# A change to a kernel

A Trainium2 kernel in raw Bass. Each change is traced through the code before it is run; then its result is given, and at the end why.

## The inputs

From the reference program:

~~~python
D_MODEL = 1024
BATCH = 1
SEQ = 512
DEPTH = 1
DEC_BATCH = 1
DEC_SEQ = 32
PAST_LEN = 256
CHUNK = 64
EPS = 1e-6
NEG = -1e30
N_HEADS_A = 16
N_KV_A = 4
GROUP_A = N_HEADS_A // N_KV_A
HEAD_DIM_A = D_MODEL // N_HEADS_A
WINDOW = 128
WIN_CHUNKS = WINDOW // CHUNK
BAND = (WIN_CHUNKS + 1) * CHUNK
N_HEADS_B = 4
DV_B = D_MODEL // N_HEADS_B
DK_B = DV_B // 2
GATE_RANK = 16
GATE_TAU = 16.0
GLA_BLOCK = 16
D_FF = (((8 * D_MODEL + 2) // 3 + 255) // 256) * 256
WA_Q = N_HEADS_A * HEAD_DIM_A
WA_KV = N_KV_A * HEAD_DIM_A
WB_K = N_HEADS_B * DK_B
WB_V = N_HEADS_B * DV_B
SPLIT_SIZES = (WA_Q, WA_KV, WA_KV, WB_K, WB_K, WB_V, WB_V, GATE_RANK, D_MODEL, D_MODEL)
SPLIT_POINTS = tuple(int(v) for v in np.cumsum(SPLIT_SIZES)[:-1])
P_IN = int(sum(SPLIT_SIZES))
kernel_name = "hybrid_swa_sink_gla_stream_step"
_drawn_inputs = setup_inputs
def setup_inputs(seed: int = 0) -> dict:
    key = jax.random.key(seed)
    ks = jax.random.split(key, 20)
    nrm = lambda k, shape, s: jax.random.normal(k, shape, jnp.float32) * s
    L = min(WINDOW, PAST_LEN)
    return {
        "x_prompt": nrm(ks[0], (BATCH, SEQ, D_MODEL), 1.0),
        "x_sample": nrm(ks[1], (DEC_BATCH, DEC_SEQ, D_MODEL), 1.0),
        "cache_swa_k": nrm(ks[2], (DEPTH, DEC_BATCH, L, N_KV_A, HEAD_DIM_A), 1.0),
        "cache_swa_v": nrm(ks[3], (DEPTH, DEC_BATCH, L, N_KV_A, HEAD_DIM_A), 1.0),
        "state_gla": nrm(ks[4], (DEPTH, DEC_BATCH, N_HEADS_B, DK_B, DV_B), 0.5),
        "w_in": nrm(ks[5], (DEPTH, D_MODEL, P_IN), D_MODEL ** -0.5),
        "w_a2": nrm(ks[6], (DEPTH, GATE_RANK, WB_K), GATE_RANK ** -0.5),
        "b_a": nrm(ks[7], (DEPTH, WB_K), 0.1),
        "g_q": 1.0 + nrm(ks[8], (DEPTH, HEAD_DIM_A), 0.02),
        "g_k": 1.0 + nrm(ks[9], (DEPTH, HEAD_DIM_A), 0.02),
        "sinks": nrm(ks[10], (DEPTH, N_HEADS_A), 0.5),
        "g_ob": 1.0 + nrm(ks[11], (DEPTH, DV_B), 0.02),
        "w_out": nrm(ks[12], (DEPTH, D_MODEL, D_MODEL), D_MODEL ** -0.5),
        "g_mix": 1.0 + nrm(ks[13], (DEPTH, D_MODEL), 0.02),
        "g_ffn": 1.0 + nrm(ks[14], (DEPTH, D_MODEL), 0.02),
        "w_gate": nrm(ks[15], (DEPTH, D_MODEL, D_FF), D_MODEL ** -0.5),
        "w_up": nrm(ks[16], (DEPTH, D_MODEL, D_FF), D_MODEL ** -0.5),
        "w_down": nrm(ks[17], (DEPTH, D_FF, D_MODEL), D_FF ** -0.5),
    }
def setup_inputs(seed=0):
    import zlib
    import numpy as np
    out = dict(_drawn_inputs(seed))
    spreads = {}
    factors = {'g_q': 40.533, 'sinks': 200.0, 'g_ob': 8.0, 'g_ffn': 4.048}
    for name, (base, spread) in spreads.items():
        noise = np.random.default_rng([zlib.crc32(name.encode()), seed]).standard_normal(out[name].shape)
        drawn = base * np.exp(spread * noise) if base else spread * noise
        out[name] = __import__('jax').numpy.asarray(drawn.astype(out[name].dtype))
    for name, factor in factors.items():
        out[name] = (out[name] * factor).astype(out[name].dtype)
    return out
~~~

## The kernel

This version passes the check below. Parts that the changes do not touch are left out, as marked.

~~~python
from contextlib import ExitStack
import numpy as np
import concourse.bass as bass
from concourse import mybir
F32 = mybir.dt.float32
F32R = mybir.dt.float32r
I32 = mybir.dt.int32
ALU = mybir.AluOpType
ACT = mybir.ActivationFunctionType
P = 128
D = 1024
SEQ = 512
DEC = 32
T = SEQ + DEC
TH = T // 2
KC = D // P
# ... lines 17 to 20 left out
HEADS_B, DK, DV = 4, 128, 256
# ... lines 22 to 28 left out
RING = 4
AHEAD = RING - 1
LN_EXP, EXP_TANH = "natural_log_exp_and_others", "exp_and_others"
TOK = [(j * P, P) for j in range(SEQ // P)] + [(SEQ, DEC)]
NJ = len(TOK)
SJ = NJ - 1
ROWS_ACT, ROWS_DVE = (0, 2, 4), (1, 3)
SCALE_ACT, SCALE_DVE = (0, 2), (1, 3, 4)
def input_tiles():
# ... lines 38 to 41 left out
    tiles += [("kA", i, [(O_KA + i * P, P)]) for i in range(2)]
    tiles += [("vA", i, [(O_VA + i * P, P)]) for i in range(2)]
    tiles += [("qA", 4 * u + i, [(O_QA + (8 * u + i) * HD, HD), (O_QA + (8 * u + 4 + i) * HD, HD)])
              for u in range(2) for i in range(4)]
    tiles += [("ga", i, [(O_GA + i * P, P)]) for i in range(KC)]
# ... lines 47 to 49 left out
IN_TILES = input_tiles()
N_IN = len(IN_TILES)
TILE_OF = {(kind, i): n for n, (kind, i, _) in enumerate(IN_TILES)}
OUT0 = N_IN
FF_GROUPS = [8, 8, 6]
GU0, DN0 = [], []
_n = OUT0 + KC
# ... lines 57 to 62 left out
USES = [2 if kind in ("vB", "vA", "kA", "qA") else 1 for kind, _, _ in IN_TILES]
# ... lines 64 to 66 left out
    return FF_GROUPS[-1] if n >= DN0[-1] else KC
def uses_before(n):
    return sum(USES[m] for m in range(n % 2, n, 2))
UNITS = [(g, j, par) for g in range(KV_A) for j in range(NJ) for par in range(2)]
NU = len(UNITS)
NB = 4
LAG_T, LAG_V = 3, 4
# ... lines 74 to 79 stand in the diff
def gate_tile(h):
    return 1 + h // 2
GLA_INPUTS = [4 * h + (4 if h else 3) for h in range(HEADS_B)]
GLA_FINISH = [n + (2 if h == HEADS_B - 1 else 1) for h, n in enumerate(GLA_INPUTS)]
def norm_order():
    order = []
    for n in range(N_IN + 1):
        if n >= 1 and IN_TILES[n - 1][0] in ("kA", "qA"):
            order.append(("post", n - 1))
        order += [("gla", h) for h in range(HEADS_B) if n == gla_tile(h, 3)]
    return order
NORMS = norm_order()
def unit_shape(u):
    g, j, par = UNITS[u]
    heads = (4 * g + par, 4 * g + 2 + par)
    lo = P if j == 0 else 0
    hi = P + DEC if j == SJ else 2 * P
    return g, j, par, heads, TOK[j][1], lo, hi
def mixer_program(nc, x_prompt, x_sample, cache_k, cache_v, state, w_in, w_a2, b_a, g_q, g_k, sinks,
                  g_ob, w_out, g_mix, g_ffn, w_gate, w_up, w_down,
                  y_prompt, y_sample, nk_p, nv_p, ns_p, nk_s, nv_s, ns_s):
    with ExitStack() as ctx:
        def sem(name):
            return ctx.enter_context(nc.semaphore(name))
        def tensor(where, name, shape, dt=F32):
            return where.enter_context(nc.sbuf_tensor(name, shape, dt))
        h_hi = tensor(ctx, "h_hi", [P, KC, T], F32R)
        h_lo = tensor(ctx, "h_lo", [P, KC, T], F32R)
        wraw, w_lo = [], []
        for r in range(RING):
            slot = ExitStack()
            wraw.append(tensor(slot, f"wraw{r}", [P, KC, P]))
            slot.close()
# ... lines 113 to 117 left out
        param = tensor(ctx, "param", [P, 24])
        eps = tensor(ctx, "eps", [P, 1])
        one = tensor(ctx, "one", [P, 1])
        sinkb = tensor(ctx, "sinkb", [P, HEADS_A])
        dist = tensor(ctx, "dist", [P, 2 * P])
        sq = tensor(ctx, "sq", [P, 2, T])
        rs = tensor(ctx, "rs", [P, T])
        rt = tensor(ctx, "rt", [P, T])
        rv = tensor(ctx, "rv", [P, T])
# ... lines 127 to 134 stand in the diff
        kout = tensor(mix, "kout", [P, 2, 2 * P])
        gla = ExitStack()
        Sin = tensor(gla, "Sin", [P, HEADS_B, DV])
        wa2 = tensor(gla, "wa2", [RANK, HEADS_B * DK])
        prow = tensor(gla, "prow", [24, P])
        srow = tensor(gla, "srow", [1, HEADS_A])
        kc_tok = tensor(gla, "kc_tok", [P, KV_A * HD])
        cmask = tensor(gla, "cmask", [P, P])
        reset = tensor(gla, "reset", [P, NJ, P + 1])
        lab = tensor(gla, "lab", [P, NJ, P + 1])
        a1T = tensor(gla, "a1T", [RANK, T])
        CB = tensor(gla, "CB", [P, HEADS_B, NJ, P + 1])
        dec = tensor(gla, "dec", [P, 2, NJ])
        att = tensor(gla, "att", [P, NJ, P])
        kot = tensor(gla, "kot", [P, NJ, P])
        S = tensor(gla, "S", [P, 3, DV])
# ... lines 151 to 154 left out
        x32 = tensor(gla, "x32", [P, SEQ])
        x64 = tensor(gla, "x64", [P, SEQ])
        tA = tensor(gla, "tA", [P, NJ * P])
        tB = tensor(gla, "tB", [P, NJ * P])
        tC = tensor(gla, "tC", [P, NJ * P])
        vB = tensor(gla, "vB", [P, 2, NJ, DV])
        Ssmp = tensor(gla, "Ssmp", [P, 2, DV])
        Sfin = tensor(gla, "Sfin", [P, 2, DV])
# ... lines 163 to 169 stand in the diff
        th = tensor(att_mem, "th", [P, 2, T])
        rbu = tensor(att_mem, "rbu", [P, T])
        mx = tensor(att_mem, "mx", [P, NB, 2])
        nm = tensor(att_mem, "nm", [P, NB, 2])
        sd = tensor(att_mem, "sd", [P, NB, 2])
        es = tensor(att_mem, "es", [P, NB, 2])
# ... lines 176 to 181 stand in the diff
        e_lo = tensor(early, "e_lo", [P, EARLY, T], F32R)
        early.close()
        rows = ExitStack()
        ffn_work = ExitStack()
        tensor(rows, "gap_gaT", [P, KC, T])
        x2T = tensor(rows, "x2T", [P, KC, T])
        xtok = tensor(rows, "xtok", [P, NJ, D])
        xTi = tensor(rows, "xTi", [P, 2, T])
        x2g = tensor(rows, "x2g", [P, 2, T])
        rows.close()
# ... lines 192 to 196 left out
        ytok = tensor(ffn_work, "ytok", [P, 2, NJ, P])
        ffn_work.close()
        mix.close()
        f_mem = ExitStack()
        f_hi = tensor(f_mem, "f_hi", [P, KC, T], F32R)
        f_lo = tensor(f_mem, "f_lo", [P, KC, T], F32R)
        f_mem.close()
        G = [ctx.enter_context(nc.psum_tensor(f"G{s}", [P, 2 * 512], F32)) for s in range(2)]
        X = [ctx.enter_context(nc.psum_tensor(f"X{s}", [P, 2 * 512], F32)) for s in range(2)]
        XB = [X[b // 2][:, 512 * (b % 2):512 * (b % 2) + 512] for b in range(4)]
        TURNED = [X[0], X[1], G[1]]
# ... lines 208 to 211 left out
        wload = [sem(f"wload{r}") for r in range(RING)]
        w_split = sem("w_split")
        pool_step = sem("pool_step")
        gemm_done = sem("gemm_done")
        set_free = [sem("set_free0"), sem("set_free1")]
        post_done = sem("post_done")
        in_x = [sem(f"in_x{j}") for j in range(NJ)]
# ... lines 219 to 236 left out
        norm_done = sem("norm_done")
# ... lines 238 to 246 left out
        gla_masked = sem("gla_masked")
        gla_kot = sem("gla_kot")
        gla_upd = sem("gla_upd")
        gla_state = sem("gla_state")
        gla_out = sem("gla_out")
        gla_sq = sem("gla_sq")
# ... lines 253 to 260 stand in the diff
        smax_ok = sem("smax_ok")
        exp_ok = sem("exp_ok")
        prob_ok = sem("prob_ok")
        pt_done = sem("pt_done")
        pt_copied = sem("pt_copied")
        pv_done = sem("pv_done")
        oa_ok = sem("oa_ok")
# ... lines 268 to 290 left out
        def _(sp):
            def load_rows(js):
                for j in js:
                    t0, nt = TOK[j]
                    src = x_sample[0] if j == SJ else x_prompt[0, t0:t0 + nt, :]
                    sp.dma_start(xtok[0:nt, j, :], src).then_inc(in_x[j], 16)
            load_rows(range(NJ))
            def twice(g):
                return g.unsqueeze(1).broadcast_to([1, 2, HD])
            for dst, src in [
# ... lines 301 to 304 left out
                    (prow[G_Q:G_Q + 1, :].rearrange("r (a n) -> r a n", a=2), twice(g_q)),
                    (prow[G_K:G_K + 1, :].rearrange("r (a n) -> r a n", a=2), twice(g_k)),
                    (srow[:, :], sinks)]:
                sp.dma_start(dst, src).then_inc(in_small, 16)
            for n, (_kind, _i, runs) in enumerate(IN_TILES):
                if n == 1:
                    sp.wait_ge(in_small, 16 * N_SMALL)
                    sp.wait_ge(in_x[SJ], 16)
                if n >= RING:
                    sp.wait_ge(gemm_done, n - RING + 1)
                at = 0
                for col, width in runs:
                    src = w_in[0, :, col:col + width].rearrange("(k p) n -> p k n", p=P)
                    sp.dma_start(wraw[n % RING][:, :, at:at + width], src).then_inc(
                        wload[n % RING], 32 // len(runs))
                    at += width
                if n == RING - 1:
                    for dst, src in [(wa2[:, :], w_a2[0]),
                                     (kc_tok[:, :], cache_k[0, 0].rearrange("t h d -> t (h d)")),
                                     (vc[:, :], cache_v[0, 0].rearrange("t h d -> t (h d)")),
                                     (Sin[:, :, :], state[0, 0].rearrange("h k v -> k h v"))]:
                        sp.dma_start(dst, src).then_inc(in_caches, 16)
            def stream(n0, turns, source, kc=KC):
                with sp.Fori(0, turns) as i:
                    for t in range(RING):
                        sp.wait_ge(gemm_done, i * RING + (n0 + t - RING + 1))
                        slot = (n0 + t) % RING
# ... lines 332 to 340 stand in the diff
                stream(GU0[g], 2 * m // RING, lambda i, t: block_of(
                    (w_gate, w_up)[t % 2], 0, KC, i * (2 * P) + (f0 + t // 2) * P))
                stream(DN0[g], KC // RING, lambda i, t: block_of(
                    w_down, f0 * P, m, i * (RING * P) + t * P), kc=m)
                f0 += m
        @block.gpsimd
        def _(pool):
# ... lines 348 to 360 left out
            def low_part(slot, kc=KC):
                pool.tensor_tensor(w_lo[slot][:, 0:kc, :], wraw[slot][:, 0:kc, :],
                                   w_hi[:, slot, 0:kc, :].bitcast(F32), ALU.subtract).then_inc(w_split, 1)
# ... lines 364 to 374 left out
        def _(pe):
            def chunk(slot, ps, kc, last, b_hi, b_lo):
                for b in range(2):
                    cols = slice(b * TH, (b + 1) * TH)
                    o = ps[:, 512 * b:512 * b + TH]
                    pe.matmul(o, w_hi[:, slot, kc, :], b_hi[:, kc, cols], start=(kc == 0), stop=False)
                    pe.matmul(o, w_hi[:, slot, kc, :], b_lo[:, kc, cols], start=False, stop=False)
                    mm = pe.matmul(o, w_lo[slot][:, kc, :], b_hi[:, kc, cols], start=False, stop=(kc == last))
                return mm
# ... lines 384 to 388 left out
            def turn_input(c):
# ... lines 390 to 394 left out
                for j, (t0, nt) in enumerate(TOK):
                    mm = pe.transpose(TURNED[c % 3][:, t0:t0 + nt], xtok[0:nt, j, c * P:(c + 1) * P],
                                      ident[0:nt, 0:nt])
                mm.then_inc(x_turned, 1)
            for c in range(3):
                turn_input(c)
            def gate_logits(h):
# ... lines 402 to 406 left out
                for b in range(2):
                    mm = pe.matmul(X[h % 2][:, 512 * b:512 * b + TH], wa2[:, h * DK:(h + 1) * DK],
                                   a1T[:, b * TH:(b + 1) * TH], start=True, stop=True)
                mm.then_inc(z_done, 1)
            def second_use(n):
                ps = G[n % 2]
                pe.wait_ge(set_free[n % 2], uses_before(n) + 1)
                if IN_TILES[n][0] in ("vB", "vA"):
                    for j, (t0, nt) in enumerate(TOK):
                        mm = pe.transpose(ps[0:nt, j * P:(j + 1) * P], raw[:, n % 2, t0:t0 + nt], ident[:, :])
                else:
                    for b in range(2):
                        mm = pe.matmul(ps[:, 512 * b:512 * b + TH], head_ones[:, :],
                                       sq[:, n % 2, b * TH:(b + 1) * TH], start=True, stop=True)
                mm.then_inc(post_done, 1)
            def gla_scores(h):
# ... lines 423 to 426 left out
                for c in range(NJ - 1):
# ... lines 428 to 434 left out
                    pe.transpose(XB[3][:, k], kT[:, h % 2, k], ident[:, :])
                s = slice(SEQ, T)
                pe.matmul(XB[2][0:DEC, 0:DEC], kL[:, s], qL[:, s], start=True, stop=True)
                pe.transpose(XB[2][0:DEC, P:2 * P], kT[:, h % 2, s], ident[:, :]).then_inc(gla_att, 1)
            def gla_updates(h):
                pe.wait_ge(gla_masked, h + 1)
                pe.wait_ge(gla_kot, h + 1)
                for f in range(2):
                    n = TILE_OF["vB", 2 * h + f]
                    pe.wait_ge(set_free[n % 2], uses_before(n) + 2)
                for c in range(NJ - 1):
                    pe.matmul(XB[c // 2][:, (c % 2) * DV:(c % 2 + 1) * DV], kot[:, c, :],
                              vB[:, h % 2, c, :], start=True, stop=True)
                pe.matmul(XB[3][:, 0:DV], kot[0:DEC, SJ, :], vB[0:DEC, h % 2, SJ, :],
                          start=True, stop=True).then_inc(gla_upd, 1)
            def gla_outputs(h):
                pe.wait_ge(gla_state, h + 1)
                for f in range(2):
                    v = slice(f * P, (f + 1) * P)
                    for c in range(NJ - 1):
                        k = slice(c * P, (c + 1) * P)
                        pe.matmul(XB[2 + f][:, k], vB[:, h % 2, c, v], att[:, c, :], start=True, stop=(c == 0))
                        if c >= 1:
                            pe.matmul(XB[2 + f][:, k], S[:, c - 1, v], qT[:, h % 2, k], start=False, stop=True)
                    pe.matmul(XB[f][:, 0:DEC], vB[0:DEC, h % 2, SJ, v], att[0:DEC, SJ, 0:DEC],
                              start=True, stop=False)
                    mm = pe.matmul(XB[f][:, 0:DEC], Sin[:, h, v], qT[:, h % 2, SEQ:T], start=False, stop=True)
                mm.then_inc(gla_out, 1)
            def gla_squares(h):
                pe.wait_ge(gla_sum, h + 1)
                for b in range(2):
                    mm = pe.matmul(X[0][:, 512 * b:512 * b + TH], ones[:, :],
                                   sq[:, 0, b * TH:(b + 1) * TH], start=True, stop=True)
                mm.then_inc(gla_ssq, 1)
            def keys_out():
                pe.wait_ge(norm_done, NORMS.index(("post", TILE_OF["kA", 1])) + 1)
                pe.wait_ge(gla_norm, HEADS_B)
                for u in range(2):
                    pe.transpose(XB[0][:, u * P:(u + 1) * P], kAT[:, u, SEQ - P:SEQ], ident[:, :])
                    pe.transpose(XB[1][0:DEC, u * P:(u + 1) * P], kAT[:, u, SEQ:T], ident[:, :])
                    mm = pe.transpose(XB[2][:, u * P:(u + 1) * P], kc_tok[:, u * P:(u + 1) * P], ident[:, :])
                mm.then_inc(kt_done, 1)
            def unit_scores(u):
# ... lines 478 to 497 stand in the diff
                pe.wait_ge(prob_ok, u + 1)
                if u >= 1:
                    pe.wait_ge(pt_copied, u)
                for a in range(2):
                    for kt in range(lo // P, 2):
                        nk = min(hi - kt * P, P)
                        c0 = (2 * a + kt) * P
                        mm = pe.transpose(XB[2][0:nk, c0:c0 + nq], prob[0:nq, u % NB, a, kt * P:kt * P + nk],
                                          ident[0:nq, 0:nq])
                mm.then_inc(pt_done, 1)
            def unit_values(u):
                g, j, par, heads, nq, lo, hi = unit_shape(u)
# ... lines 510 to 512 left out
                o = XB[3][par * HD:(par + 1) * HD, 0:2 * P].rearrange("p (a n) -> p a n", a=2)[:, :, 0:nq]
                for kt in range(lo // P, 2):
                    nk = min(hi - kt * P, P)
# ... lines 516 to 519 left out
                    mm = pe.matmul(o, v, probT[0:nk, u % 2, :, kt, 0:nq], start=(kt == lo // P), stop=(kt == 1))
                mm.then_inc(pv_done, 1)
# ... lines 522 to 537 left out
            for u in range(NU + LAG_V):
                n, k = UNIT0 + u // 2, 3 + 4 * (u % 2)
                if u < NU:
# ... lines 541 to 545 left out
            for n in range(N_IN):
# ... lines 547 to 549 left out
                for kc in range(KC):
# ... lines 551 to 554 left out
                    mm = chunk(n % RING, G[n % 2], kc, KC - 1, h_hi, h_lo)
                    if kc == KC - 1:
                        mm.then_inc(gemm_done, 1)
                    for step, args in beside.get((n, kc), ()):
                        step(*args)
            def turn_residual(i):
                if i == 0:
                    for j in range(NJ):
                        pe.wait_ge(in_x[j], 32)
                    pe.wait_ge(oa_ok, NU)
                else:
                    pe.wait_ge(xt_ok, i)
                for j, (t0, nt) in enumerate(TOK):
                    mm = pe.transpose(X[0][:, t0:t0 + nt], xtok[0:nt, j, i * P:(i + 1) * P], ident[0:nt, 0:nt])
                mm.then_inc(xt_done, 1)
            for i in range(KC):
# ... lines 571 to 573 left out
                for kc in range(KC):
# ... lines 575 to 577 left out
                    mm = chunk(n % RING, G[n % 2], kc, KC - 1, m_hi, m_lo)
                    if kc == KC - 1:
                        mm.then_inc(gemm_done, 1)
# ... lines 581 to 584 left out
            def turn_rows(i):
# ... lines 586 to 589 left out
                for j, (t0, nt) in enumerate(TOK):
                    mm = pe.transpose(X[i % 2][0:nt, j * P:(j + 1) * P], x2T[:, i, t0:t0 + nt], ident[:, :])
                mm.then_inc(yt_done, 1)
            for n in range(GU0[0], GU0[0] + RING):
                pe.wait_ge(w_split, n + 1)
                pe.wait_ge(set_free[n % 2], uses_before(n))
                for kc in range(KC):
                    if n == GU0[0]:
                        pe.wait_ge(f_ok, kc + 1)
                    mm = chunk(n % RING, G[n % 2], kc, KC - 1, f_hi, f_lo)
                    if kc == KC - 1:
                        mm.then_inc(gemm_done, 1)
                    if n == GU0[0] and kc == KC - 1:
                        pe.wait_ge(x2_sum, KC)
                        for b in range(2):
                            mm = pe.matmul(X[1][:, 512 * b:512 * b + TH], ones[:, :],
                                           rv[:, b * TH:(b + 1) * TH], start=True, stop=True)
                        mm.then_inc(x2_ssq, 1)
            for g, m in enumerate(FF_GROUPS):
                with pe.Fori(1 if g == 0 else 0, 2 * m // RING) as i:
                    for t in range(RING):
# ... lines 611 to 613 left out
                        for kc in range(KC):
                            mm = chunk(n % RING, G[n % 2], kc, KC - 1, f_hi, f_lo)
                        mm.then_inc(gemm_done, 1)
                before = sum(FF_GROUPS[:g])
                if g < len(FF_GROUPS) - 1:
                    with pe.Fori(0, KC // RING) as i:
                        for t in range(RING):
# ... lines 621 to 623 left out
                            for kc in range(m):
                                if t == 0:
                                    pe.wait_ge(mid_ok, before + kc + 1)
                                mm = chunk(n % RING, G[n % 2], kc, m - 1, h_hi, h_lo)
                            mm.then_inc(gemm_done, 1)
                else:
                    for i in range(KC):
# ... lines 631 to 633 left out
                        for kc in range(m):
                            if i == 0:
                                pe.wait_ge(mid_ok, before + kc + 1)
                            mm = chunk(n % RING, G[n % 2], kc, m - 1, h_hi, h_lo)
                        mm.then_inc(gemm_done, 1)
# ... lines 639 to 642 left out
        def _(act):
            steps = [0]
            def link(ins):
                steps[0] += 1
                ins.then_inc(act_step, 1)
                act.wait_ge(act_step, steps[0])
            def high_part(n, turn=None, kc=KC):
                slot = n % RING
                if turn is None:
                    act.wait_ge(wload[slot], 32 * (n // RING + 1))
                    if n >= RING:
                        act.wait_ge(gemm_done, n - RING + 1)
                else:
                    act.wait_ge(wload[slot], turn * 32 + 32 * (n // RING + 1))
                    act.wait_ge(gemm_done, turn * RING + (n - RING + 1))
                act.activation(w_hi[:, slot, 0:kc, :], wraw[slot][:, 0:kc, :], ACT.Copy).then_inc(hi_done, 1)
# ... lines 659 to 670 left out
            act.activation(rt[:, 0:NJ], rs[:, 0:NJ], ACT.Exp, scale=-0.5).then_inc(r_ok, 1)
# ... lines 672 to 679 left out
            for c in range(KC):
# ... lines 681 to 683 left out
                act.activation(h_hi[:, c, :], TURNED[c % 3][:, 0:T], ACT.Copy,
                               scale=param[:, G_MIX + c:G_MIX + c + 1]).then_inc(h_hi_ok, 1)
            def gate_logs(h):
# ... lines 687 to 689 left out
                act.activation(h2(tB[:, 0:T]), halves(X[h % 2]), ACT.Abs,
                               bias=param[:, B_A + h:B_A + h + 1]).then_inc(z_abs, 1)
# ... lines 692 to 696 left out
            def gla_exps(h, part):
# ... lines 698 to 705 left out
                elif part == 1:
                    act.wait_ge(d_ok, 5 * h + 2)
                    act.activation(tB[:, 0:SEQ], tA[:, 0:SEQ], ACT.Exp, scale=1.0 / TAU).then_inc(e_ok, 1)
                    act.wait_ge(d_ok, 5 * h + 3)
                    act.activation(tC[:, 0:SEQ], tA[:, 0:SEQ], ACT.Exp, scale=1.0 / TAU).then_inc(e_ok, 1)
# ... lines 711 to 716 left out
            def gla_copy_keys(h):
                act.wait_ge(gla_att, h + 1)
                link(act.activation(kot[:, 0:4, :], XB[3].rearrange("p (c n) -> p c n", c=4), ACT.Copy))
                act.activation(kot[0:DEC, SJ, :], XB[2][0:DEC, P:2 * P], ACT.Copy).then_inc(gla_kot, 1)
# ... lines 721 to 729 left out
            def root():
                link(act.activation(rs[:, :], rv[:, :], ACT.Ln))
                act.activation(rt[:, :], rs[:, :], ACT.Exp, scale=-0.5).then_inc(r_ok, 1)
            def free_raw(n):
                last = [m for m in POST_TILES if m < n and m % 2 == n % 2]
                if last and IN_TILES[last[-1]][0] in ("kA", "qA"):
                    act.wait_ge(norm_done, NORMS.index(("post", last[-1])) + 1)
                elif last:
                    act.wait_ge(post_done, POST_TILES.index(last[-1]) + 1)
            def read_out(n):
                kind, i, _ = IN_TILES[n]
                s = n % 2
                ps = halves(G[s])
                act.wait_ge(gemm_done, n + 1)
                if kind == "a1":
                    act.activation(h2(a1T[:, :]), ps[0:RANK], ACT.Copy).then_inc(set_free[s], 1)
                elif kind in ("kB", "qB"):
                    if i >= 2:
                        act.wait_ge(gla_out, i - 1)
                    dst = (kT if kind == "kB" else qT)[:, i % 2, :]
                    act.activation(h2(dst), ps, ACT.Copy,
                                   scale=1.0 if kind == "kB" else float(DK) ** -0.5).then_inc(set_free[s], 1)
                elif kind in ("vB", "vA"):
                    free_raw(n)
                    act.activation(h2(raw[:, s, :]), ps, ACT.Copy).then_inc(set_free[s], 1)
                elif kind in ("kA", "qA"):
# ... lines 756 to 758 left out
                    act.activation(h2(raw[:, s, :]), ps, ACT.Copy).then_inc(set_free[s], 1)
                elif kind == "ga":
# ... lines 761 to 765 left out
                elif kind == "rb":
                    if i >= 1:
                        act.wait_ge(set_free[s], uses_before(n))
                    act.activation(h2(th[:, 0, :]), ps, ACT.Tanh, scale=0.5).then_inc(tanh_ok, 1)
                elif kind == "gb":
                    if i >= 1:
                        act.wait_ge(gb_used, i)
# ... lines 773 to 780 stand in the diff
                act.dma_start(nk_s[0, 0].rearrange("t h d -> t (h d)"), kout[0:DEC, 1, :]).then_inc(out_sem, 16)
                for i in range(2):
                    n = TILE_OF["vA", i]
# ... lines 784 to 789 stand in the diff
                act.dma_start(ns_s[0, 0, h], Ssmp[:, h % 2, :]).then_inc(s_out[h % 2], 16)
            def unit_exp(u):
                g, j, par, heads, nq, lo, hi = unit_shape(u)
                s = u % NB
                act.wait_ge(smax_ok, u + 1)
                for a in range(2):
                    act.activation(prob[0:nq, s, a, lo:hi], prob[0:nq, s, a, lo:hi], ACT.Exp,
                                   bias=nm[0:nq, s, a:a + 1], accum_out=sm[0:nq, s, a:a + 1])
                act.activation(es[0:nq, s, :], sd[0:nq, s, :], ACT.Exp).then_inc(exp_ok, 1)
            def unit_copy(u):
                g, j, par, heads, nq, lo, hi = unit_shape(u)
                act.wait_ge(pt_done, u + 1)
                if u >= 2:
                    act.wait_ge(pv_done, u - 1)
                src = XB[2].rearrange("p (a k n) -> p a k n", a=2, k=2)
                if j < SJ and lo == 0:
                    act.activation(probT[:, u % 2, :, :, :], src, ACT.Copy).then_inc(pt_copied, 1)
                    return
                for kt in range(lo // P, 2):
                    nk = min(hi - kt * P, P)
                    ins = act.activation(probT[0:nk, u % 2, :, kt, 0:nq], src[0:nk, :, kt, 0:nq], ACT.Copy)
                ins.then_inc(pt_copied, 1)
            def slot(u):
                if LAG_T <= u < NU + LAG_T:
                    unit_copy(u - LAG_T)
                if 0 <= u < NU:
                    unit_exp(u)
            def merged_high_part(i):
                act.wait_ge(m_ok, i + 1)
                dst = e_hi if i < EARLY else h_hi
                act.activation(dst[:, i, :], obT[:, i, :], ACT.Copy).then_inc(m_hi_ok, 1)
            for n in range(N_IN):
# ... lines 822 to 824 left out
                if n >= 1 and IN_TILES[n - 1][0] in ("kA", "qA"):
# ... lines 826 to 842 left out
                if n == TILE_OF["ga", 0]:
                    act.preload_act_table_set(EXP_TANH)
                slot(2 * (n - UNIT0))
                if n == N_IN - 1:
# ... lines 847 to 849 left out
                    act.wait_ge(gemm_done, N_IN)
                    for i in range(EARLY, EARLY + 2):
                        merged_high_part(i)
                read_out(n)
                if n == GLA_INPUTS[0]:
                    gla_exps(0, 1)
                if n == GLA_FINISH[-1]:
# ... lines 857 to 862 stand in the diff
                        states_out(h)
                        gla_copy_out(h)
                if n == KEYS_OUT:
                    keys_out()
            for i in range(EARLY + 2, KC):
                merged_high_part(i)
            high_part(N_IN - 1 + AHEAD)
            act.wait_ge(out_sem, 64)
            for i in range(KC):
                n = OUT0 + i
# ... lines 873 to 875 left out
                act.activation(xTi[:, i % 2, :], X[0][:, 0:T], ACT.Copy).then_inc(xt_ok, 1)
# ... lines 877 to 880 left out
                act.activation(f_hi[:, i, :], x2g[:, i % 2, :], ACT.Copy).then_inc(f_hi_ok, 1)
                high_part(n + AHEAD)
            act.preload_act_table_set(LN_EXP)
            act.wait_ge(norm_done, len(NORMS) + 1)
            root()
            act.preload_act_table_set(EXP_TANH)
            def gate_up_turn(n0, i, chunks=lambda n: KC):
                for r in range(2):
# ... lines 889 to 893 left out
                    act.activation(h_hi[:, bass.ds(i * 2 + r, 1), :], fa[:, r:r + 1, :], ACT.Copy)\
# ... lines 895 to 908 left out
            def rows_out(i):
# ... lines 910 to 914 left out
                act.activation(ytok[0:DEC, i % 2, SJ, :], X[i % 2][0:DEC, SEQ:SEQ + P], ACT.Copy).then_inc(y_ok, 1)
# ... lines 916 to 919 left out
                act.dma_start(y_sample[0, :, c], ytok[0:DEC, i % 2, SJ, :]).then_inc(y_out[i % 2], 16)
# ... lines 921 to 929 left out
        def _(dve):
            steps = [0]
            def link(ins):
                steps[0] += 1
                ins.then_inc(dve_step, 1)
                dve.wait_ge(dve_step, steps[0])
            def refine(x, r, t, done=None):
# ... lines 937 to 941 left out
                else:
                    ins.then_inc(done, 1)
            dve.memset(ones[:, :], 1.0).then_inc(const_dve, 1)
            dve.memset(rv[:, 0:NJ], 1.0).then_inc(const_dve, 1)
# ... lines 946 to 963 left out
            dve.tensor_copy(param[:, :], G[0][:, 0:24]).then_inc(param_ok, 1)
            dve.wait_ge(x_root, 1)
            for part in range(2):
                for j in SCALE_DVE:
                    x = xtok[0:TOK[j][1], j, part * D // 2:(part + 1) * D // 2]
                    dve.tensor_scalar(x, x, rt[0:TOK[j][1], j:j + 1], None, ALU.mult).then_inc(x_scaled_dve, 1)
# ... lines 970 to 982 left out
            def gate_sums(h):
# ... lines 984 to 993 left out
                dve.tensor_tensor_scan(CB[:, h, :, :].rearrange("p c n -> p (c n)"),
                                       reset[:, :, :].rearrange("p c n -> p (c n)"),
                                       lab[:, :, :].rearrange("p c n -> p (c n)"), 0.0,
                                       ALU.mult, ALU.add).then_inc(cum_ok, 1)
            def gla_inputs(h, part):
# ... lines 999 to 1005 left out
                def from_boundary(w):
# ... lines 1007 to 1013 left out
                    dve.tensor_tensor(d2, cc[:, :, :, w // 2:w], edge, ALU.subtract).then_inc(d_ok, 1)
                def decayed(w, x, t):
                    x1, x2 = halves_of(w, x[:, :])
                    e1, e2 = halves_of(w, t[:, 0:SEQ])
                    k1, _ = halves_of(w, k[:, 0:SEQ])
                    _, q2 = halves_of(w, q[:, 0:SEQ])
                    dve.tensor_tensor(x1, k1, e1, ALU.mult)
                    link(dve.tensor_tensor(x2, q2, e2, ALU.mult))
                if part == 0:
# ... lines 1023 to 1029 left out
                    dve.tensor_tensor(by(32, tA[:, :].rearrange("p (c n) -> p c n", n=P), NJ), by(32, c, NJ),
                                      mid, ALU.subtract).then_inc(d_ok, 1)
# ... lines 1032 to 1047 left out
                dve.tensor_tensor(x2, halves_of(P, q[:, 0:SEQ])[1], e2, ALU.mult).then_inc(d_ok, 1)
# ... lines 1049 to 1052 left out
                dve.tensor_tensor(q, q, tC[:, 0:T], ALU.mult).then_inc(gla_in, 1)
            def gla_mask(h):
# ... lines 1055 to 1059 left out
                for a in (0, 64):
                    link(dve.tensor_copy(att[a:a + 32, 0:4, a + 32:a + 64], b4(XB[1])[a:a + 32, :, a + 32:a + 64]))
                dve.wait_ge(gla_kot, h + 1)
                dve.tensor_tensor(att[0:DEC, SJ, 0:DEC], XB[2][0:DEC, 0:DEC], cmask[0:DEC, 0:DEC],
                                  ALU.mult).then_inc(gla_masked, 1)
            def gla_states(h):
# ... lines 1066 to 1068 left out
                add = lambda c: XB[c // 2][:, (c % 2) * DV:(c % 2 + 1) * DV]
                link(dve.tensor_copy(S[:, 0, :], add(0)))
                for c in range(1, 4):
                    dst = S[:, c, :] if c < 3 else Sfin[:, h % 2, :]
                    link(dve.scalar_tensor_tensor(out=dst, in0=S[:, c - 1, :], scalar=dec[:, h % 2, c:c + 1],
                                                  in1=add(c), op0=ALU.mult, op1=ALU.add))
                dve.scalar_tensor_tensor(out=Ssmp[:, h % 2, :], in0=Sin[:, h, :], scalar=dec[:, h % 2, SJ:SJ + 1],
                                         in1=XB[3][:, 0:DV], op0=ALU.mult, op1=ALU.add).then_inc(gla_state, 1)
            def mean_square(ps, scale, read):
                dve.tensor_scalar(h2(rv[:, :]), halves(ps), scale, EPS, ALU.mult, ALU.add).then_inc(*read)
# ... lines 1079 to 1081 left out
            def gla_norms(h):
                k = NORMS.index(("gla", h))
# ... lines 1084 to 1087 left out
                refine(rv[:, :], rt[:, :], rs[:, :])
                for f in range(2):
                    o = obT[:, 2 * h + f, :]
                    ins = dve.scalar_tensor_tensor(out=o, in0=o, scalar=param[:, G_OB + f:G_OB + f + 1],
                                                   in1=rt[:, :], op0=ALU.mult, op1=ALU.mult)
                ins.then_inc(norm_done, 1)
            def second_use(n):
                kind, i, _ = IN_TILES[n]
                dve.wait_ge(post_done, POST_TILES.index(n) + 1)
                ps, s = G[n % 2], n % 2
                if kind in ("vB", "vA"):
                    dst = vB[:, (i // 2) % 2] if kind == "vB" else vA
                    f = slice((i % 2) * P, (i % 2) * P + P)
                    link(dve.tensor_copy(dst[:, 0:4, f], ps[:, 0:SEQ].rearrange("p (j n) -> p j n", n=P)))
                    dve.tensor_copy(dst[0:DEC, SJ, f], ps[0:DEC, SEQ:SEQ + P]).then_inc(set_free[s], 1)
                else:
                    mean_square(ps, 1.0 / HD, (set_free[s], 1))
# ... lines 1105 to 1113 stand in the diff
                        dve.wait_ge(s_out[r], 32 * HEADS_B // 2)
                    dve.wait_ge(gla_ssq, HEADS_B)
                hs = slice(2 * pair, 2 * pair + 2)
                for h in range(2 * pair, 2 * pair + 2):
                    slope = float(np.float32(2.0 ** (-8.0 * (h + 1) / HEADS_A)))
                    ins = dve.tensor_scalar(bias[:, h, :], dist[:, :], -slope, None, ALU.mult)
                link(ins)
                dve.memset(bias[0:CHUNK, hs, 2 * P - CHUNK:2 * P], NEG)
                link(dve.memset(bias[CHUNK:P, hs, 0:CHUNK], NEG))
            def unit_max(u):
                g, j, par, heads, nq, lo, hi = unit_shape(u)
                s = u % NB
                dve.wait_ge(qk_done, u + 1)
                if u >= NB:
                    dve.wait_ge(pt_done, u - NB + 1)
                for a, head in enumerate(heads):
                    ins = dve.tensor_tensor_reduce(
                        prob[0:nq, s, a, lo:hi], XB[u % 2][0:nq, a * 2 * P + lo:a * 2 * P + hi],
                        bias[0:nq, head, lo:hi], 1.0, NEG, ALU.add, ALU.max, mx[0:nq, s, a:a + 1])
                link(ins)
                sink = sinkb[0:nq, heads[0]:heads[1] + 1:2]
                link(dve.tensor_tensor(mx[0:nq, s, :], mx[0:nq, s, :], sink, ALU.max))
                link(dve.tensor_scalar(nm[0:nq, s, :], mx[0:nq, s, :], -1.0, None, ALU.mult))
                dve.tensor_tensor(sd[0:nq, s, :], sink, nm[0:nq, s, :], ALU.add).then_inc(smax_ok, 1)
            def unit_scale(u):
                g, j, par, heads, nq, lo, hi = unit_shape(u)
                s = u % NB
                dve.wait_ge(exp_ok, u + 1)
                link(dve.tensor_tensor(den[0:nq, s, :], sm[0:nq, s, :], es[0:nq, s, :], ALU.add))
                link(dve.reciprocal(rd[0:nq, s, :], den[0:nq, s, :]))
                for a in range(2):
                    o = prob[0:nq, s, a, lo:hi]
                    ins = dve.tensor_scalar(o, o, rd[0:nq, s, a:a + 1], 0.5, ALU.mult, ALU.mult)
                ins.then_inc(prob_ok, 1)
            def unit_out(u):
                g, j, par, heads, nq, lo, hi = unit_shape(u)
                dve.wait_ge(pv_done, u + 1)
                for i in (2 * g, 2 * g + 1):
                    n = TILE_OF["ga", i]
                    dve.wait_ge(set_free[n % 2], uses_before(n) + 1)
                r = slice(par * HD, (par + 1) * HD)
                o = gaT[r, 2 * g:2 * g + 2, TOK[j][0]:TOK[j][0] + nq]
                src = XB[3][r, 0:2 * P].rearrange("p (a n) -> p a n", a=2)[:, :, 0:nq]
                dve.scalar_tensor_tensor(out=o, in0=o, scalar=1.0, in1=src, op0=ALU.add, op1=ALU.mult)\
                    .then_inc(oa_ok, 1)
            def slot(u):
                if 1 <= u <= NU:
# ... lines 1161 to 1165 left out
            def gates(n):
                kind, i, _ = IN_TILES[n]
# ... lines 1168 to 1175 left out
                elif kind == "gb":
                    dve.wait_ge(set_free[s], uses_before(n) + 1)
                    dve.scalar_tensor_tensor(out=obT[:, i, :], in0=th[:, 1, :], scalar=1.0, in1=obT[:, i, :],
                                             op0=ALU.add, op1=ALU.mult).then_inc(gb_used, 1)
                    dve.wait_ge(gb_used, i + 1)
            def merge(i):
                dve.wait_ge(oa_ok, 2 * NJ * (i // 2 + 1))
                dve.tensor_tensor(obT[:, i, :], obT[:, i, :], gaT[:, i, :], ALU.add).then_inc(m_ok, 1)
            def merged_low_part(i):
                dve.wait_ge(m_hi_ok, i + 1)
                hi, lo = (e_hi, e_lo) if i < EARLY else (h_hi, h_lo)
                dve.tensor_tensor(lo[:, i, :], obT[:, i, :], hi[:, i, :].bitcast(F32), ALU.subtract)\
                    .then_inc(m_lo_ok, 1)
            merged = 0
            for n in range(N_IN):
# ... lines 1191 to 1208 left out
                slot(2 * (n - UNIT0))
                if n == N_IN - 1:
                    dve.wait_ge(m_ok, 2 * EARLY)
                    for i in range(EARLY):
                        merged_low_part(i)
                    dve.wait_ge(gemm_done, N_IN)
                    for i in range(EARLY, EARLY + 2):
                        merged_low_part(i)
                gates(n)
                slot(2 * (n - UNIT0) + 1)
# ... lines 1219 to 1224 stand in the diff
                        UNIT0 + (2 * NJ * (merged // 2 + 1) - 1 + LAG_V) // 2 <= n:
                    merge(merged)
                    merged += 1
            for i in range(EARLY + 2, KC):
                merged_low_part(i)
            def add_squares(c):
# ... lines 1231 to 1236 left out
            def f_low_part(c):
                dve.wait_ge(f_hi_ok, c + 1)
                dve.tensor_tensor(f_lo[:, c, :], x2g[:, c % 2, :], f_hi[:, c, :].bitcast(F32), ALU.subtract)\
                    .then_inc(f_ok, 1)
            dve.wait_ge(qk_done, NU)
            dve.wait_ge(out_sem, 64)
            for i in range(KC):
                n = OUT0 + i
                dve.wait_ge(gemm_done, n + 1)
# ... lines 1246 to 1251 left out
                dve.tensor_scalar(x2g[:, i % 2, :], x2T[:, i, :], param[:, G_FFN + i:G_FFN + i + 1], None,
                                  ALU.mult).then_inc(f_in, 1)
# ... lines 1254 to 1258 left out
            k = len(NORMS)
            dve.wait_ge(x2_ssq, 1)
            mean_square(X[1], 1.0 / D, (norm_done, 1))
            dve.wait_ge(norm_done, k + 1)
            dve.wait_ge(r_ok, k + 2)
            refine(rv[:, :], rt[:, :], rs[:, :])
            dve.wait_ge(xt_done, KC)
            before = 0
            for g, m in enumerate(FF_GROUPS):
                with dve.Fori(0, m // 2) as i:
                    for r in range(2):
# ... lines 1270 to 1272 left out
                        dve.wait_ge(gemm_done, i * RING + (n + 1))
# ... lines 1274 to 1285 left out
                        dve.wait_ge(gemm_done, i * RING + (n + 2))
# ... lines 1287 to 1291 left out
                        dve.tensor_tensor(h_lo[:, at, :], fa[:, r:r + 1, :], h_hi[:, at, :].bitcast(F32),
                                          ALU.subtract).then_inc(mid_ok, 1)
                before += m
                with dve.Fori(0, KC // RING) as i:
                    for t in range(RING):
                        n = DN0[g] + t
                        dve.wait_ge(gemm_done, i * RING + (n + 1))
# ... lines 1299 to 1304 left out
def kernel(**inputs):
# ... lines 1306 to 1309 left out
    for name in _INS:
        a = np.ascontiguousarray(inputs[name])
        arrays[f"in_{name}_dram"] = a
        args.append(nc.dram_tensor(f"in_{name}_dram", a.shape, mybir.dt.from_np(a.dtype),
                                   kind="ExternalInput").ap())
# ... lines 1315 to 1319 left out
~~~

## The check

Each version is built for the chip and then run in the instruction-level simulator with its race detector on. The run must end, and the outputs must be finite and agree with the reference within bounds. A version can fail by a data race, a semaphore race, a deadlock, NaN or inf, wrong values, a read of memory that it has not written, or a refusal by the build. The simulator fills memory that was never written with NaN and refuses most reads of bytes that still belong to an earlier tile. The race detector takes semaphore waits and drains, with what follows from them, as order. Queue order serves between TensorE's matmuls and transposes, except in the row-tile case below; on another engine it does not order a compute instruction's write after an earlier compute instruction's read, whatever the distance. It also counts as data races, when nothing orders them, two engines on one PSUM bank and 32-partition quadrant, reads included; two matmuls from different row tiles of one tiling mode into one bank and quadrant; and two Pool instructions in which different Q7 cores both read or both write the same 16 partitions, the cores being counted from each operand's start partition. A wait on an engine's compute instruction covers its earlier compute instructions. Most reads of SBUF or PSUM bytes last written under another tensor's name are refused, padding included.

## Change 1, to the kernel above

~~~diff
--- before.py
+++ after.py
@@ -74,6 +74,7 @@
 UNIT0 = TILE_OF["ga", 1]
 EARLY = 3
 KEYS_OUT = TILE_OF["qA", 2]
+KEYS_LOW = TILE_OF["ga", 0]
 BIAS0 = TILE_OF["qA", 1]
 def gla_tile(h, step):
     return 7 + 4 * h + (0, 1, 1, 2)[step]
@@ -127,8 +128,13 @@
         G_MIX, G_FFN, B_A, G_OB, G_Q, G_K = 0, 8, 16, 20, 22, 23
         mix = ExitStack()
         obT = tensor(mix, "obT", [P, KC, T])
-        kAT = tensor(mix, "kAT", [P, 2, T])
-        kcT = tensor(mix, "kcT", [P, 2, P])
+        kA = ExitStack()
+        kAT = tensor(kA, "kAT", [P, 2, T])
+        kA.close()
+        k_lo = tensor(mix, "k_lo", [P, 2, T], F32R)
+        k_hi = tensor(mix, "k_hi", [P, 2, T], F32R)
+        kc_hi = tensor(mix, "kc_hi", [P, 2, P], F32R)
+        kc_lo = tensor(mix, "kc_lo", [P, 2, P], F32R)
         vA = tensor(mix, "vA", [P, NJ, KV_A * HD])
         vc = tensor(mix, "vc", [P, KV_A * HD])
         raw = tensor(mix, "raw", [P, 2, T])
@@ -163,7 +169,7 @@
         gla.close()
         att_mem = ExitStack()
         gaT = tensor(att_mem, "gaT", [P, KC, T])
-        qAT = tensor(att_mem, "qAT", [P, KC, T])
+        q_hi = tensor(att_mem, "q_hi", [P, KC, T], F32R)
         bias = tensor(att_mem, "bias", [P, HEADS_A, 2 * P])
         prob = tensor(att_mem, "prob", [P, NB, 2, 2 * P])
         probT = tensor(att_mem, "probT", [P, 2, 2, 2, P])
@@ -176,6 +182,7 @@
         sm = tensor(att_mem, "sm", [P, NB, 2])
         den = tensor(att_mem, "den", [P, NB, 2])
         rd = tensor(att_mem, "rd", [P, NB, 2])
+        q_lo = tensor(att_mem, "q_lo", [P, KC, T], F32R)
         att_mem.close()
         early = ExitStack()
         e_hi = tensor(early, "e_hi", [P, EARLY, T], F32R)
@@ -253,8 +260,11 @@
         gla_sum = sem("gla_sum")
         gla_ssq = sem("gla_ssq")
         gla_norm = sem("gla_norm")
+        q_normed = sem("q_normed")
+        qk_hi_ok = sem("qk_hi_ok")
         kt_done = sem("kt_done")
         kt_out = sem("kt_out")
+        k_split = sem("k_split")
         out_sem = sem("out_sem")
         s_out = [sem("s_out0"), sem("s_out1")]
         qk_done = sem("qk_done")
@@ -332,9 +342,13 @@
                         sp.dma_start(wraw[slot][:, 0:kc, :], source(i, t)).then_inc(wload[slot], 32)
             def block_of(w, row0, kc, col):
                 return w[0, row0:row0 + kc * P, bass.ds(col, P)].rearrange("(k p) n -> p k n", p=P)
-            stream(OUT0, 1, lambda i, t: block_of(w_out, 0, KC, t * P))
-            sp.wait_ge(pt_done, NU)
-            load_rows(range(NJ))
+            for t in range(RING):
+                if t == RING - 1:
+                    sp.wait_ge(pt_done, NU)
+                    load_rows(range(NJ))
+                sp.wait_ge(gemm_done, OUT0 + t - RING + 1)
+                slot = (OUT0 + t) % RING
+                sp.dma_start(wraw[slot][:, :, :], block_of(w_out, 0, KC, t * P)).then_inc(wload[slot], 32)
             stream(OUT0 + RING, KC // RING - 1, lambda i, t: block_of(w_out, 0, KC, (i + 1) * (RING * P) + t * P))
             f0 = 0
             for g, m in enumerate(FF_GROUPS):
@@ -478,20 +492,24 @@
                 g, j, par, heads, nq, lo, hi = unit_shape(u)
                 if u == 0:
                     pe.wait_ge(kt_out, 1)
+                    pe.wait_ge(k_split, 1)
                     pe.wait_ge(norm_done, len(NORMS))
                 if u >= 2:
                     pe.wait_ge(smax_ok, u - 1)
                 hf = slice((g % 2) * HD, (g % 2) * HD + HD)
                 t0 = TOK[j][0]
                 for a, head in enumerate(heads):
-                    q = qAT[hf, 4 * (g // 2) + head % 4, t0:t0 + nq]
+                    q = (hf, 4 * (g // 2) + head % 4, slice(t0, t0 + nq))
                     o = XB[u % 2][0:nq, a * 2 * P:(a + 1) * 2 * P]
                     if j == SJ:
-                        pe.matmul(o[:, 0:P], q, kcT[hf, g // 2, :], start=True, stop=True)
-                        mm = pe.matmul(o[:, P:P + DEC], q, kAT[hf, g // 2, SEQ:T], start=True, stop=True)
+                        bands = [(o[:, 0:P], kc_hi, kc_lo, (hf, g // 2, slice(0, P))),
+                                 (o[:, P:P + DEC], k_hi, k_lo, (hf, g // 2, slice(SEQ, T)))]
                     else:
-                        mm = pe.matmul(o[:, lo:hi], q, kAT[hf, g // 2, t0 - P + lo:t0 - P + hi],
-                                       start=True, stop=True)
+                        bands = [(o[:, lo:hi], k_hi, k_lo, (hf, g // 2, slice(t0 - P + lo, t0 - P + hi)))]
+                    for ob, b_hi, b_lo, k in bands:
+                        pe.matmul(ob, q_hi[q], b_hi[k], start=True, stop=False)
+                        pe.matmul(ob, q_hi[q], b_lo[k], start=False, stop=False)
+                        mm = pe.matmul(ob, q_lo[q], b_hi[k], start=False, stop=True)
                 mm.then_inc(qk_done, 1)
             def unit_turn(u):
                 g, j, par, heads, nq, lo, hi = unit_shape(u)
@@ -773,8 +791,8 @@
                     act.activation(h2(th[:, 1, :]), ps, ACT.Tanh, scale=0.5).then_inc(set_free[s], 1)
             def keys_out():
                 act.wait_ge(kt_done, 1)
-                link(act.activation(kout[:, 0, :], XB[0][:, 0:2 * P], ACT.Copy))
-                link(act.activation(kcT[:, :, :], XB[2][:, 0:2 * P].rearrange("p (u n) -> p u n", u=2), ACT.Copy))
+                act.activation(kout[:, 0, :], XB[0][:, 0:2 * P], ACT.Copy)
+                act.activation(kc_hi[:, :, :], XB[2][:, 0:2 * P].rearrange("p (u n) -> p u n", u=2), ACT.Copy)
                 act.activation(kout[0:DEC, 1, :], XB[1][0:DEC, 0:2 * P], ACT.Copy).then_inc(kt_out, 1)
                 act.wait_ge(kt_out, 1)
                 act.dma_start(nk_p[0, 0].rearrange("t h d -> t (h d)"), kout[:, 0, :]).then_inc(out_sem, 16)
@@ -784,6 +802,14 @@
                     act.wait_ge(set_free[n % 2], uses_before(n) + 2)
                 act.dma_start(nv_p[0, 0].rearrange("t h d -> t (h d)"), vA[:, SJ - 1, :]).then_inc(out_sem, 16)
                 act.dma_start(nv_s[0, 0].rearrange("t h d -> t (h d)"), vA[0:DEC, SJ, :]).then_inc(out_sem, 16)
+            def split_high(n):
+                kind, i, _ = IN_TILES[n]
+                if kind == "kA":
+                    act.wait_ge(norm_done, NORMS.index(("post", n)) + 1)
+                    act.activation(k_hi[:, i, :], kAT[:, i, :], ACT.Copy).then_inc(qk_hi_ok, 1)
+                else:
+                    act.wait_ge(q_normed, i + 1)
+                    act.activation(q_hi[:, i, :], raw[:, n % 2, :], ACT.Copy).then_inc(qk_hi_ok, 1)
             def states_out(h):
                 act.wait_ge(gla_state, h + 1)
                 act.dma_start(ns_p[0, 0, h], Sfin[:, h % 2, :]).then_inc(s_out[h % 2], 16)
@@ -857,6 +883,8 @@
                     gla_exps(HEADS_B - 1, 2)
                 if n < N_IN - 1:
                     high_part(n + AHEAD)
+                if n >= 1 and IN_TILES[n - 1][0] in ("kA", "qA"):
+                    split_high(n - 1)
                 slot(2 * (n - UNIT0) + 1)
                 for h in range(HEADS_B):
                     if n == gla_tile(h, 2):
@@ -1105,9 +1133,20 @@
                     dve.wait_ge(set_free[s], uses_before(n) + 2)
                     dve.wait_ge(r_ok, NORMS.index(("post", n)) + 2)
                     refine(rv[:, :], rt[:, :], rs[:, :])
-                    dst, g = (kAT, G_K) if kind == "kA" else (qAT, G_Q)
-                    dve.scalar_tensor_tensor(out=dst[:, i, :], in0=raw[:, s, :], scalar=param[:, g:g + 1],
-                                             in1=rt[:, :], op0=ALU.mult, op1=ALU.mult).then_inc(norm_done, 1)
+                    dst, g, done = (kAT[:, i, :], G_K, norm_done) if kind == "kA" else (raw[:, s, :], G_Q, q_normed)
+                    dve.scalar_tensor_tensor(out=dst, in0=raw[:, s, :], scalar=param[:, g:g + 1],
+                                             in1=rt[:, :], op0=ALU.mult, op1=ALU.mult).then_inc(done, 1)
+            def query_low(n):
+                i = IN_TILES[n][1]
+                dve.wait_ge(qk_hi_ok, 2 + i + 1)
+                dve.tensor_tensor(q_lo[:, i, :], raw[:, n % 2, :], q_hi[:, i, :].bitcast(F32), ALU.subtract)\
+                    .then_inc(norm_done, 1)
+            def keys_low():
+                dve.wait_ge(kt_out, 1)
+                dve.tensor_tensor(kc_lo[:, :, :], XB[2][:, 0:2 * P].rearrange("p (u n) -> p u n", u=2),
+                                  kc_hi[:, :, :].bitcast(F32), ALU.subtract)
+                dve.tensor_tensor(k_lo[:, :, :], kAT[:, :, :], k_hi[:, :, :].bitcast(F32), ALU.subtract)\
+                    .then_inc(k_split, 1)
             def biases(pair):
                 if pair == 0:
                     for r in range(2):
@@ -1219,6 +1258,10 @@
                 for h in range(HEADS_B):
                     if n == gla_tile(h, 3):
                         gla_norms(h)
+                if n >= 1 and IN_TILES[n - 1][0] == "qA":
+                    query_low(n - 1)
+                if n == KEYS_LOW:
+                    keys_low()
                 if BIAS0 <= n < BIAS0 + HEADS_A // 2:
                     biases(n - BIAS0)
                 while merged < KC and TILE_OF["gb", merged] <= n and \
~~~

### Trace

1. Hunks in order.
- `KEYS_LOW = TILE_OF["ga", 0]` is a new tile index.
- `kAT` moves into its own stack, closed at once. `k_lo`, `k_hi`, `kc_hi`, `kc_lo` (F32R) replace `kAT` and `kcT` in `mix`.
- `qAT` becomes `q_hi`, at the same place in `att_mem`.
- `q_lo` [P, 8, 544] is added as the last tensor of `att_mem`.
- Semaphores `q_normed`, `qk_hi_ok`, `k_split` are added.
- On SP, `stream(OUT0, 1, ...)` is unrolled, and `pt_done` and `load_rows` now come before its fourth load.
- `unit_scores` issues three F32R matmuls per band.
- `keys_out` on ScalarE loses two links and writes `kc_hi`.
- `split_high` is added on ScalarE. The q normalisation writes `raw` in place, and `query_low` and `keys_low` are added on VectorE.
- The VectorE loop calls `query_low`, then `keys_low`, then `biases`.

2. Tile numbers. `GLA_INPUTS` and `gla_tile` fit one a1 tile and four tiles per head (the exact lines are left out), so kA are 17 and 18, vA 19 and 20, qA 21 to 28, ga from 29. Then `gla_tile(3, 2)` = 7+12+1 = 20, `gla_tile(3, 3)` = 21, `BIAS0` = 22, `KEYS_OUT` = 23, `KEYS_LOW` = 29 and `UNIT0` = 30.

3. Aliasing of `kAT` and `k_lo`: does any read of `kAT` follow the write of `k_lo`? Both are 2·544·4 = 4352 bytes at one address. `kAT` is read by PE in `keys_out`, by `split_high` and by `keys_low`. PE raises `kt_done`, ScalarE waits for it and raises `kt_out`, and `keys_low` opens with `dve.wait_ge(kt_out, 1)`. The `k_hi` writes at n = 18 and 19 are earlier ScalarE work, covered by the same count. The subtract then goes elementwise in place, and `k_lo` is read only after `k_split`. No stale name is met.

4. `XB[2]` is read by ScalarE for `kc_hi` and again by VectorE in `keys_low`. Could the two meet, or a PE write intrude? `kt_out` separates the readers. The next printed PE write there is `unit_turn(0)`, which waits `prob_ok` 1, raised by VectorE in a unit slot after n = 29. The operands are one PSUM and one SBUF input, which VectorE may take.

5. The handshake around `raw`, for tile 21 (slot 1). At n = 22 VectorE normalises into `raw` and raises `q_normed` to 1. ScalarE waits `q_normed` 1, writes `q_hi[:, 0]` and raises `qk_hi_ok` to 3 (two kA, then this). `query_low` waits 2+0+1 = 3, writes `q_lo[:, 0]` and raises `norm_done`. The next writer of slot 1 is `read_out(23)`, whose `free_raw` waits for that `norm_done`. A middle tile, 25, needs `qk_hi_ok` 7; the last, 28, needs 10, and ten increments exist. No gla norm falls between a q normalisation and its `query_low`, so the `NORMS` indices hold. No cycle is seen.

6. The SP reorder: can waiting for `pt_done` NU before load OUT0+3 starve the units? Units need tiles up to `UNIT0 + u // 2` and their gates, all below `OUT0`; loads OUT0 to OUT0+2 are already issued. The fourth is needed by `high_part(n + AHEAD)` at n = OUT0, after all units. This closes.

7. Score matmuls: each band runs `start=True`, then two accumulating, then the next band begins. Groups sharing a bank are not open together, so the clearing of written-bits that the Trainium skill's PSUM page describes harms no partial sum. Operands share partitions `hf`.

8. Space, in bytes per partition.
- Outer tensors: `h_hi` and `h_lo` 34816; `wraw` with `w_lo` over it 16384; `w_hi` 16384; `ident`, `ones` and `head_ones` about 1536; `param`, `eps`, `one` and `sinkb` 168; `dist` 1024; `sq` 4352; `rs`, `rt` and `rv` 6528. Sum 81192.
- `mix`: 17408 + 4352 + 4352 + 1024 + 1024 + 5120 + 1024 + 4352 + 2048 = 40704.
- `att_mem`: 17408 + 17408 + 16384 + 8192 + 4096 + 4352 + 2176 + 7·32 + 17408 = 87648.

The total is 209544, under the about 208 KiB that the Trainium skill's SBUF page gives as usable. It fits by about 3,200, with some declarations left out.

9. What did `q_lo` land on? Its offset inside `att_mem` is 87648 − 17408 = 70240, so it spans 70240 to 87648. The `gla` tensors start at the same base. `Sin` 4096, `wa2` 2048, `prow` 512, `srow` 64, `kc_tok` 1024, `cmask` 512, `reset` 2580, `lab` 2580, `a1T` 2176, `CB` 10320, `dec` 40, `att` 2560, `kot` 2560 and `S` 3072 sum to 34144. Lines 151 to 154 are left out; the names used but not declared elsewhere are `kT`, `qT` (two heads by T) and `kL`, `qL` (indexed to T), 13056 in all, giving 47200. `x32` and `x64` bring 51296, `tA` to `tC` 58976, `vB` 69216. So `Ssmp` is about 69216 to 71264 and `Sfin` 71264 to 73312.

10. So `q_lo[:, 0]`, 70240 to 72416, covers `Ssmp[:, 1]`, `Sfin[:, 0]` and the start of `Sfin[:, 1]`. Those are DMA sources: `act.dma_start(ns_p[0, 0, h], Sfin[:, h % 2, :])` and the `Ssmp` one, for heads 2 and 3, the latter issued at n = 20. Their completion is told by `s_out`.

11. Who waits for `s_out` before the write? `biases(0)` holds `dve.wait_ge(s_out[r], 32 * HEADS_B // 2)`, value 64 on each, covering all four heads. It runs at n = `BIAS0` = 22. The loop calls `query_low(n - 1)` earlier in that same iteration, so `q_lo[:, 0]` is written before the wait.

12. Is there another path? `query_low` waits `qk_hi_ok` 3, a ScalarE instruction. ScalarE issued the DMAs, but issue is not completion; the Trainium skill's DMA page makes the full semaphore count the proof that a transfer is done. No ScalarE wait on `s_out` is printed. Any wait before a reuse of `Sfin[:, h % 2]` could cover only heads 0 and 1. Nothing printed orders the reads for heads 2 and 3 before the write.

13. `q_hi[:, 0]` at 17408 lies on `CB`, and later chunks lie on `att`, `kot` and `S`. Its writer waits `q_normed`, which VectorE raises after `gla_norms(3)` at n = 21, itself behind the PE squares and outputs. That one is ordered.

14. Weighing: the name aliasing, counts, PSUM order and space hold. The one fault is the write of `q_lo[:, 0]` at n = 22 against outgoing state DMAs, with the `s_out` wait standing one call too late. The missing order exists on every schedule, even if the transfer usually ends in time. The residual doubt is the layout in lines 151 to 154 and unseen ScalarE waits. Forecast: the race detector reports a data race between the `Ssmp` or `Sfin` DMA reads and the VectorE write.

Verdict before the run: it fails with a data race (chance of passing: 12 in 100).

### Result

The version failed with a data race.

~~~text
RaceCondition: Single-core race (core 0)
WRITE(q_lo) without proper synchronization with prior op READ(Sfin) that updates s_out0 to 48, but this WRITE only waited on s_out0 >= 32. The prior op is SDMA packets on HWDGE queue of Activation (qActDynamicHW) engines 0,1,2,3,4,5,6,7,8,9,10,11,12,13,14,15 (#4 on engine 0).
Prior Instruction I-6699 : ACT DMACopy wait:S[gla_state]>=3 out=[dt.float32@out_4_dram_set+65536:[[256, 128], [1, 256]]] in=[dt.float32@Sfin_set:[[512, 128], [1, 256]]] queue=qActDynamicHW mode=Copy oob_is_err=True cce_op=AluOpType.bypass single_packet=False ant_dge_precooked=True  update:S[s_out0]+=16
Current Instruction I-8224 : DVE TensorTensor wait:S[qk_hi_ok]>=3 out=[dt.float32r@q_lo_set:[[4352, 128], [1, 544]]] in=[dt.float32@raw_set+544:[[1088, 128], [1, 544]], dt.float32@q_hi_set:[[4352, 128], [1, 544]]] op=AluOpType.subtract  update:S[norm_done]++1
~~~

## Trying a fix

Steps 10 and 11 found this: the write is `query_low(21)` (`qk_hi_ok` 3, `raw_set+544`), the read head 2's `ns_p` DMA from `Sfin`, raising `s_out0` to 48 while VectorE had waited for 32 only. The repair must put `biases(0)`, with its waits for 64, before the first `query_low`.

~~~diff
--- before.py
+++ after.py
@@ -1259,10 +1259,10 @@
                     if n == gla_tile(h, 3):
                         gla_norms(h)
+                if BIAS0 <= n < BIAS0 + HEADS_A // 2:
+                    biases(n - BIAS0)
                 if n >= 1 and IN_TILES[n - 1][0] == "qA":
                     query_low(n - 1)
                 if n == KEYS_LOW:
                     keys_low()
-                if BIAS0 <= n < BIAS0 + HEADS_A // 2:
-                    biases(n - BIAS0)
                 while merged < KC and TILE_OF["gb", merged] <= n and \
                         UNIT0 + (2 * NJ * (merged // 2 + 1) - 1 + LAG_V) // 2 <= n:
~~~

Each `s_out` takes two heads times two DMAs of 16, so 64 means that all its reads are done, and every `q_lo` write now follows both waits. ScalarE issues the last state DMAs at n = 20 and `gla_norms(3)` precedes at n = 21, so no waiting cycle arises. No count or byte changes. The remaining risk is a second fault in left-out lines, such as the reuse of `raw` or an operand rule for the F32R matmuls. Chance of passing: 86 in 100.

The patched version passed the check.

The race is gone and no second fault showed. The patch cures it: the waits for 64 on both `s_out` now precede each `q_lo` write. It was not run on a chip. "The repair must put `biases(0)`" is too strong: the waits alone need to come first. The bias arithmetic now also stands before `query_low` in all eight iterations, an order that the race did not need. No part of the change is lost.

## Why change 1 failed

The Trainium skill's DMA page gives the rule: only the full increment means the data has moved. Before the change `att_mem` ended at 70240, below `Sfin`, and its small tiles, which lie on `Ssmp` in the trace's layout, were written by units that start after `biases(0)` and its waits. The end of `rbu` lies on `Ssmp` there too; the lines that write it are left out.

A chip could send `q_lo` values out as head 2's state; likely rare, since the copy is issued six tiles earlier (not run).

The trace in hindsight. Steps 9 to 12 decided it, and they hold: offset 70240, the `Sfin` overlap, and `query_low` called before the wait in `biases(0)`. Step 9 guessed that left-out lines 151 to 154 hold `kT`, `qT`, `kL` and `qL`; the message confirms the `Sfin` overlap. Step 14's doubt about unseen waits is settled by "only waited on s_out0 >= 32". Steps 2 and 5 leaned on left-out lines; `raw_set+544` and `qk_hi_ok` >= 3 confirm slot 1 and the first qA tile. The overlaps with `Ssmp[:, 1]` and head 3 are not named by the message. Step 8's space sum also used left-out lines; the build got past it. The patched version passed, which bears out the handshake, the PSUM order and the SP reorder of steps 3 to 7 under this check.

To carry over. When a tensor is appended to a region that overlays closed tensors, compute which of them the new bytes cover, and check that every earlier use of those bytes is ordered before the new tensor's first write on them. For an outgoing DMA a wait for its full count before that write gives this order, and one that only precedes an older overlay's write is not enough.
